# A change to a kernel

A Trainium2 kernel in raw Bass. Each change is traced through the code before it is run; then its result is given, and at the end why.

## The inputs

From the reference program:

~~~python
D_MODEL = 2048
BATCH = 1
SEQ = 256
DEPTH = 2
HEAD_DIM = 128
N_SB_HEADS = D_MODEL // (2 * HEAD_DIM)
N_FOX_HEADS = D_MODEL // (2 * HEAD_DIM)
SB_WIDTH = N_SB_HEADS * HEAD_DIM
FOX_WIDTH = N_FOX_HEADS * HEAD_DIM
IN_WIDTH = 3 * SB_WIDTH + 3 * FOX_WIDTH + N_FOX_HEADS
N_MLA_HEADS = 16
Q_LORA_RANK = 512
KV_LORA_RANK = 512
QK_NOPE_DIM = 128
QK_ROPE_DIM = 64
QK_HEAD_DIM = QK_NOPE_DIM + QK_ROPE_DIM
V_HEAD_DIM = 128
DOWN_WIDTH = Q_LORA_RANK + KV_LORA_RANK + QK_ROPE_DIM
D_FF = 4 * D_MODEL
BLOCK_Q = 128
ROPE_THETA = 10000.0
EPS = 1e-6
FORGET_BIAS_CENTER = 3.0
N_EVEN = (DEPTH + 1) // 2
N_ODD = DEPTH // 2
kernel_name = "hybrid_stickbreak_fox_mla_sqrelu"
_drawn_inputs = setup_inputs
def setup_inputs(seed: int = 0) -> dict:
    key = jax.random.key(seed)
    ks = jax.random.split(key, 24)
    def dense(k, shape, fan_in):
        return jax.random.normal(k, shape, jnp.float32) * (fan_in ** -0.5)
    def gain(k, shape):
        return 1.0 + 0.02 * jax.random.normal(k, shape, jnp.float32)
    x = jax.random.normal(ks[0], (BATCH, SEQ, D_MODEL), jnp.float32)
    offsets = jax.random.randint(ks[1], (BATCH, 1), 0, 2048, dtype=jnp.int32)
    positions = offsets + jnp.arange(SEQ, dtype=jnp.int32)[None, :]
    return {
        "x": x,
        "positions": positions,
        "ln_mix_g": gain(ks[2], (DEPTH, D_MODEL)),
        "ln_mlp_g": gain(ks[3], (DEPTH, D_MODEL)),
        "sf_w_in": dense(ks[4], (N_EVEN, D_MODEL, IN_WIDTH), D_MODEL),
        "sf_b_f": FORGET_BIAS_CENTER + 0.1 * jax.random.normal(ks[5], (N_EVEN, N_FOX_HEADS), jnp.float32),
        "fox_q_g": gain(ks[6], (N_EVEN, HEAD_DIM)),
        "fox_k_g": gain(ks[7], (N_EVEN, HEAD_DIM)),
        "sf_w_o": dense(ks[8], (N_EVEN, SB_WIDTH + FOX_WIDTH, D_MODEL), SB_WIDTH + FOX_WIDTH),
        "mla_w_down": dense(ks[9], (N_ODD, D_MODEL, DOWN_WIDTH), D_MODEL),
        "mla_q_a_g": gain(ks[10], (N_ODD, Q_LORA_RANK)),
        "mla_kv_a_g": gain(ks[11], (N_ODD, KV_LORA_RANK)),
        "mla_w_uq": dense(ks[12], (N_ODD, Q_LORA_RANK, N_MLA_HEADS * QK_HEAD_DIM), Q_LORA_RANK),
        "mla_w_ukv": dense(ks[13], (N_ODD, KV_LORA_RANK, N_MLA_HEADS * (QK_NOPE_DIM + V_HEAD_DIM)), KV_LORA_RANK),
        "mla_q_g": gain(ks[14], (N_ODD, QK_HEAD_DIM)),
        "mla_k_g": gain(ks[15], (N_ODD, QK_HEAD_DIM)),
        "mla_w_o": dense(ks[16], (N_ODD, N_MLA_HEADS * V_HEAD_DIM, D_MODEL), N_MLA_HEADS * V_HEAD_DIM),
        "mlp_w_up": dense(ks[17], (DEPTH, D_MODEL, D_FF), D_MODEL),
        "mlp_w_down": dense(ks[18], (DEPTH, D_FF, D_MODEL), D_FF),
    }
def setup_inputs(seed=0):
    import zlib
    import numpy as np
    out = dict(_drawn_inputs(seed))
    spreads = {}
    factors = {'ln_mix_g': 3.981,
     'sf_b_f': 40.848,
     'fox_q_g': 8.0,
     'fox_k_g': 8.0,
     'mla_q_a_g': 8.0,
     'mla_kv_a_g': 8.0,
     'mla_q_g': 8.0,
     'mla_k_g': 8.0}
    for name, (base, spread) in spreads.items():
        noise = np.random.default_rng([zlib.crc32(name.encode()), seed]).standard_normal(out[name].shape)
        drawn = base * np.exp(spread * noise) if base else spread * noise
        out[name] = __import__('jax').numpy.asarray(drawn.astype(out[name].dtype))
    for name, factor in factors.items():
        out[name] = (out[name] * factor).astype(out[name].dtype)
    return out
~~~

## The kernel

This version passes the check below. Parts that the changes do not touch are left out, as marked.

~~~python
from contextlib import ExitStack
import math
import numpy as np
import concourse.bass as bass
from concourse import mybir
F32 = mybir.dt.float32
F32R = mybir.dt.float32r
I32 = mybir.dt.int32
ALU = mybir.AluOpType
ACT = mybir.ActivationFunctionType
AX_X = mybir.AxisListType.X
P = 128
T = 256
TT = T // P
D = 2048
KT = D // P
HD = 128
NHG = 8
# ... lines 19 to 21 left out
NOPE, ROPE = 128, 64
# ... lines 23 to 29 left out
N = 512
AHEAD = 4
SLOTS = 4
COL_GROUPS = ((0, 1), (2, 3))
GROUPS = 4
def plan_chunks():
    def full(matrix, col, width=N, k_tiles=KT):
        return [(matrix, 4, 4 * P * l, col, width) for l in range(k_tiles // 4)]
    first = []
    for g in range(GROUPS):
        if g == 2:
            first.append(("f", "narrow", [("w_in", KT, 0, 6 * NHG * HD, NHG)]))
        for j, what in enumerate("qkv"):
# ... lines 43 to 45 left out
    second = [("ckv", "rows", full("w_down", RANK)),
              ("cq", "rows", full("w_down", 0)),
              ("kpe", "narrow", [("w_down", KT, 0, 2 * RANK, ROPE)])]
# ... lines 49 to 61 left out
def pieces_of(chunks, start):
    out, n = {}, start
    for _, _, loads in chunks:
        for _, kts, _, _, width in loads:
# ... lines 66 to 69 left out
def shape_of(n):
    return SHAPES.get(n, (2, N))
def chunk_starts(chunks, start):
    out, n = {}, start
    for name, _, loads in chunks:
        out[name] = n
        n += 2 * len(loads)
    return out
AT0, AT1 = chunk_starts(MIX0, P_MIX0), chunk_starts(MIX1, P_MIX1)
ROWS0 = {c[0]: n for n, c in enumerate(x for x in MIX0 if x[1] != "cols")}
ROWS1 = {c[0]: n + len(ROWS0) for n, c in enumerate(x for x in MIX1 if x[1] != "cols")}
UP0, UP1 = 0, 4 * NB
ADDED_WO0, ADDED_MLP0, ADDED_WO1, ADDED_MLP1 = 0, 4, 4 + 4 * NB, 8 + 4 * NB
# ... lines 83 to 88 stand in the diff
def out_bank(c):
    return 2 * ((c + 1) % 2)
def up_set(c):
    return (c + 1) % 2
def plan_steps():
    plan = {}
    def at(n, *steps):
        plan.setdefault(n, []).extend(steps)
# ... lines 97 to 104 left out
        at(base[g] + 20, ("turn", 4 * g + 2))
        at(base[g] + 22, ("turn", 4 * g + 3))
    o = AT0["o0"]
    for e in range(4):
        at(o + e + 2, ("probs", 12 + e))
    for e in range(4):
        at(min(o + e + 3, o + 5), ("out", 12 + e))
# ... lines 112 to 118 stand in the diff
    at(9, ("first_r", 0))
    at(10, ("rows", "q0"))
    at(11, ("angles", 0))
    at(13, ("sines", 0))
    for o in (AT0["o0"], AT1["o0"]):
        for c in range(3):
            at(o + 8 * (c + 1) + 2, ("turn_x", c))
# ... lines 126 to 155 left out
                pass
            elif kind == "rows":
                at(at_[name] + 2 * len(loads) - 1, ("rows", name))
            elif kind == "narrow":
                at(at_[name] + 1, ("narrow", name))
                at(at_[name] + 2, ("rows", name))
    for n in (AT0["o0"] - 1, AT0["o0"] + 5, AT1["o0"] - 1, AT1["o0"] + 5):
# ... lines 163 to 169 stand in the diff
def steps_after(n):
    return STEPS.get(n, [])
def build(nc, x, positions, ln_mix_g, ln_mlp_g, sf_w_in, sf_b_f, fox_q_g, fox_k_g, sf_w_o,
          mla_w_down, mla_q_a_g, mla_kv_a_g, mla_w_uq, mla_w_ukv, mla_q_g, mla_k_g, mla_w_o,
          mlp_w_up, mlp_w_down, out):
    matrices = {"w_in": sf_w_in[0], "w_o": sf_w_o[0], "w_down": mla_w_down[0], "w_ukv": mla_w_ukv[0],
                "w_uq": mla_w_uq[0], "mla_w_o": mla_w_o[0]}
    with ExitStack() as ctx:
        def sb(name, shape, dt=F32):
            return ctx.enter_context(nc.sbuf_tensor(name, shape, dt))
        def sem(name):
            return ctx.enter_context(nc.semaphore(name))
        x_tok = sb("x_tok", [P, TT, D])
        h = sb("h", [P, KT, 2, T], F32R)
        a = sb("a", [P, KT, 2, T], F32R)
# ... lines 185 to 228 left out
        o_buf = nat[:, 1, :, T:2 * T]
# ... lines 230 to 239 left out
        s_buf = nat[:, 0].rearrange("p s (k t) -> p (s k) t", t=T)
        y_buf = nat[:, 1].rearrange("p s (k t) -> p (s k) t", t=T)
        zm, e0, sp, w_t = (lambda b: heads[:, b], heads[:, 2], lambda b: heads[:, 3 + b], lambda b: heads[:, 5 + b])
        def out_on_pool(n):
            return 16 <= n < 30
        def latent_tile(k):
# ... lines 246 to 255 stand in the diff
        pieces_used = sem("pieces_used")
        r_ready = sem("r_ready")
        rows_read, cols_read = sem("rows_read"), sem("cols_read")
        right_read = sem("right_read")
        consts = sem("consts")
        const_step = sem("const_step")
# ... lines 262 to 273 left out
        turned, turn_read = sem("turned"), sem("turn_read")
# ... lines 275 to 283 left out
        out_done, out_hi, out_ready = sem("out_done"), sem("out_hi"), sem("out_ready")
        out_copied = sem("out_copied")
# ... lines 286 to 302 left out
        def half_piece(n, which):
            kts, width = shape_of(n)
            if narrow(n):
                return narrow_piece(n)[:, :, which]
            return halves[:, n % SLOTS, which, 0:flat(kts, width)]
# ... lines 308 to 312 left out
        def _(sp_):
            def free_slot(load, extra=0):
                if load >= SLOTS:
                    sp_.wait_ge(lo_done, 2 * load - 2 * SLOTS + 2 + 2 * extra)
                    if not isinstance(extra, int):
                        sp_.nop()
            def straight(chunks, load):
                for _, _, loads in chunks:
                    for matrix, kts, row, col, width in loads:
# ... lines 322 to 339 stand in the diff
                            sp_.dma_start(pos_i[:], positions[0].rearrange("(s p) -> p s", p=P),
                                          allow_slow_non_contiguous=True).then_inc(pos_loaded, 16)
                            for dst, src in ((rope_g[:, 0, :], mla_q_g[0, NOPE:QKD]),
                                             (rope_g[:, 1, :], mla_k_g[0, NOPE:QKD]), (b_f[:], sf_b_f[0])):
                                sp_.dma_start(dst, src.partition_broadcast(P)).then_inc(vecs_loaded, 16)
            def mlp(layer, load0):
                w_up, w_down = mlp_w_up[layer], mlp_w_down[layer]
                with sp_.Fori(0, NB) as b:
                    for c in range(8):
                        for l in range(4):
                            load = load0 + 4 * c + l
                            free_slot(load, 32 * b)
                            dst = raw[:, load % SLOTS].rearrange("p (k n) -> p k n", k=4)
                            if c < 4:
                                src = w_up[4 * P * l:4 * P * (l + 1), bass.ds(b * D + c * N, N)]
                            else:
                                src = w_down[bass.ds(b * D + 4 * P * l, 4 * P), (c - 4) * N:(c - 3) * N]
                            sp_.dma_start(dst, src.rearrange("(k p) n -> p k n", p=P))\
                               .then_inc(raw_loaded[load % SLOTS], 16)
            def load_x(s):
                cols = slice(s * T, (s + 1) * T)
                sp_.dma_start(x_tok[:, :, cols], x[0, :, cols].rearrange("(s p) n -> p s n", p=P))\
                   .then_inc(x_loaded[s], 16)
            load_x(0)
# ... lines 364 to 368 left out
            for c in range(3):
                cols = slice(c * N, (c + 1) * N)
                sp_.wait_ge(x_added, final + c + 1)
                sp_.dma_start(out[0, :, cols].rearrange("(s p) n -> p s n", p=P), x_tok[:, :, cols])\
                   .then_inc(out_stored, 16)
            sp_.wait_ge(x_half, 1)
            sp_.dma_start(out[0, 0:P, 3 * N:], x_tok[:, 0, 3 * N:]).then_inc(out_stored, 16)
            sp_.wait_ge(x_added, final + 4)
            sp_.dma_start(out[0, P:T, 3 * N:], x_tok[:, 1, 3 * N:]).then_inc(out_stored, 16)
            sp_.wait_ge(out_stored, 80)
        @block.gpsimd
        def _(pool):
# ... lines 381 to 398 left out
            for c in (0, 2 * P):
                pool.affine_select(out=sb_mask[:, c:c + P], in_=sb_mask[:, c:c + P], compare_op=ALU.is_gt,
                                   fill=NEG, base=0, pattern=[[1, P]], channel_multiplier=-1)
                last = pool.affine_select(out=sm_mask[:, c:c + P], in_=sm_mask[:, c:c + P], compare_op=ALU.is_ge,
                                          fill=NEG, base=0, pattern=[[-1, P]], channel_multiplier=1)
            last.then_inc(consts, 1)
# ... lines 405 to 417 left out
            def split_out(n):
                pool.wait_ge(out_copied, n - 15)
                mine(pool.tensor_copy(a[:, n % KT, 0], o_buf[:, n % 2]))
                pool.tensor_tensor(a[:, n % KT, 1], o_buf[:, n % 2], a[:, n % KT, 0].bitcast(F32), ALU.subtract)\
                    .then_inc(out_ready, 1)
# ... lines 423 to 447 left out
                split_out(n)
        @block.scalar
        def _(act):
            own_steps = [0]
            def own(ins):
                own_steps[0] += 1
# ... lines 454 to 462 stand in the diff
                nc.scalar.copy(half_piece(n, 0), raw_piece(n)).then_inc(hi_done, 1)
            powers = [0]
            def power(m):
                powers[0] += 1
                act.wait_ge(rows_stat, powers[0])
                own(nc.scalar.activation(st[:, 3, 0:m], st[:, 1, 0:m], ACT.Ln))
# ... lines 469 to 471 left out
            def square_x(tt):
                for s in range(FIRST):
# ... lines 474 to 482 left out
            def h_rounded(norm, c, bank):
                act.wait_ge(x_turned, 4 * norm - 4 + c + 1)
                for i in range(4):
                    k = 4 * c + i
                    col = GAIN_COL[norm] + k
                    ins = nc.scalar.activation(h[:, k, 0], psum[:, bank + i // 2, (i % 2) * T:(i % 2 + 1) * T], ACT.Copy,
# ... lines 489 to 494 left out
            def first_x(s):
                act.wait_ge(first_turned, s + 1)
                for i in range(2):
                    k = 2 * s + i
                    ins = nc.scalar.activation(h[:, k, 0], psum[:, 4 + s % 4, i * T:(i + 1) * T], ACT.Copy,
                                               scale=gains[:, k:k + 1])
                ins.then_inc(first_hi, 1)
            act.wait_ge(gains_ready, 1)
            first_x(0)
            split_hi(0)
# ... lines 505 to 511 stand in the diff
                return nc.scalar.activation(dst, src, ACT.Copy, scale=scale)
            def square_rows(pairs):
                for src, junk, total, scale in pairs:
                    ins = nc.scalar.activation(junk, src, ACT.Square, accum_out=total,
                                               **({} if scale is None else {"scale": scale}))
                ins.then_inc(squared, 1)
            def narrow_copy(name, last_piece, no):
                act.wait_ge(pieces_used, last_piece + 1)
                width = shape_of(last_piece)[1]
                nc.scalar.copy(narrow_t[0:2 * width], psum[0:2 * width, rows_bank(no)]).then_inc(narrow_out, 1)
            def rows(name, last_piece, no):
                if name in ("f", "kpe"):
                    act.wait_ge(narrow_done, 1 + (name == "kpe"))
                    act.wait_ge(r_ready, 1 + (name == "kpe"))
                    for tt in range(TT):
                        dst, width = (fl[:, 0, tt], NHG) if name == "f" else (kpe[:, tt], ROPE)
                        ins = evict(dst, psum[:, rows_bank(no) + 1, tt * width:(tt + 1) * width], r_tok[:, tt:tt + 1])
                else:
                    ins = wide_rows(name, last_piece, no)
                ins.then_inc(rows_read, 1)
                if name == "uq7":
                    act.wait_ge(rows_read, no + 1)
# ... lines 534 to 546 left out
            def wide_rows(name, last_piece, no):
                act.wait_ge(pieces_used, last_piece + 1)
                act.wait_ge(r_ready, 1 + (no >= len(ROWS0)))
                banks = [psum[:, rows_bank(no) + tt] for tt in range(TT)]
# ... lines 551 to 580 left out
            def turn(t):
                if t < 16:
                    act.wait_ge(turned, t + 1)
                    g, what, half = t // 4, (t % 4) // 2, t % 2
                    dst = (qT, kT)[what][:, g % 2, 2 * half:2 * half + 2]
                    scale = ((SB_SCALE, None), (q_gain[:, 0:1], gains[:, 65:66]))[g // 2][what]
                    evict(dst, TURN.rearrange("p (h t) -> p h t", h=2), scale).then_inc(turn_read, 1)
            def turn_c(n):
                act.wait_ge(c_turned, n + 1)
                for i in range(2):
                    k = 2 * n + i
                    col = (70 if n < 2 else 66) + k % 4
                    ins = nc.scalar.activation(latent_tile(k)[:, 0], psum[:, 7 - n % 2, i * T:(i + 1) * T], ACT.Copy,
                                               scale=gains[:, col:col + 1])
                ins.then_inc(c_hi, 1)
            def scores(n):
                b = n % 2
                if n < NHG:
                    act.wait_ge(scores_read, n + 1)
                    own(nc.scalar.activation(e0, zm(b), ACT.Abs))
                    own(nc.scalar.activation(w_t(b), e0, ACT.Exp, scale=-1.0))
                    nc.scalar.activation(e0, w_t(b), ACT.Ln, bias=1.0).then_inc(exp_done, 1)
# ... lines 603 to 608 left out
            def probs(n):
                b = n % 2
                if n < NHG:
                    act.wait_ge(probs_read, n + 1)
                    nc.scalar.activation(w_t(b), zm(b), ACT.Exp).then_inc(probs_t, 1)
                else:
                    act.wait_ge(probs_turned, n + 1)
                    nc.scalar.copy(w_t(b), PROBS[:, 0:3 * P]).then_inc(probs_t, 1)
# ... lines 617 to 627 stand in the diff
            def mixer(chunks, start, rows_no, norm):
                n = start
                for name, kind, loads in chunks:
                    for j in range(2 * len(loads)):
# ... lines 632 to 637 stand in the diff
                                else:
                                    turned_x(norm, arg, out_bank(arg))
                            elif what == "rows":
                                rows(arg, n, rows_no[arg])
                            elif what == "narrow":
                                narrow_copy(arg, n, rows_no[arg])
                            elif what == "first_r":
                                power(TT)
                            elif what == "square_x":
                                square_x(arg)
                            elif what == "first_x":
                                first_x(arg)
# ... lines 650 to 657 left out
                            else:
                                {"turn": turn, "turn_c": turn_c, "scores": scores, "probs": probs,
                                 "out": head_out}[what](arg)
                        n += 1
            def mlp_block(layer, b0, blk):
                base = (P_MLP0, P_MLP1)[layer] + 64 * b0
                for c in range(4):
                    for j in range(7):
                        split_hi(base + 8 * c + j + AHEAD, 64 * blk)
# ... lines 667 to 669 left out
                    split_hi(base + 8 * c + 7 + AHEAD, 64 * blk)
                    act.wait_ge(y_done, (UP0, UP1)[layer] + 4 * b0 + c + 1 + 4 * blk)
                    nc.scalar.copy(a[:, 4 * c:4 * c + 4, 0, :], y_buf).then_inc(y_hi, 1)
                for c in range(4):
                    for j in range(8):
                        n = base + 32 + 8 * c + j + AHEAD
                        if n < P_END:
                            split_hi(n, 64 * blk)
# ... lines 678 to 689 left out
        def _(dve):
# ... lines 691 to 696 left out
            def split_lo(n, extra=0):
                dve.wait_ge(hi_done, n + 1 + extra)
                v.tensor_tensor(half_piece(n, 1), raw_piece(n), half_piece(n, 0).bitcast(F32), ALU.subtract)\
                 .then_inc(lo_done, 1)
# ... lines 701 to 709 left out
            def h_split(norm, c, bank):
                dve.wait_ge(h_hi, 4 * norm - 4 + c + 1)
                for i in range(4):
                    k = 4 * c + i
                    col = GAIN_COL[norm] + k
                    ins = v.scalar_tensor_tensor(out=h[:, k, 1], in0=psum[:, bank + i // 2, (i % 2) * T:(i % 2 + 1) * T],
                                                 scalar=gains[:, col:col + 1], in1=h[:, k, 0].bitcast(F32),
                                                 op0=ALU.mult, op1=ALU.subtract)
# ... lines 718 to 744 left out
            v.tensor_copy(gains[:, 0:32], psum[:, 7, 0:32]).then_inc(gains_ready, 1)
            dve.wait_ge(gains_ready, 1)
            def other_gains():
                dve.wait_ge(gains_turned, 2)
                own(v.tensor_copy(gains[:, 32:76], psum[:, 7, 0:44]))
                v.tensor_scalar(q_gain[:, 0:1], gains[:, 64:65], SB_SCALE, None, ALU.mult)
                v.tensor_scalar(q_gain[:, 1:2], gains[:, 74:75], MLA_SCALE, None, ALU.mult).then_inc(gains_ready, 1)
            def first_x(s):
                dve.wait_ge(first_hi, s + 1)
                for i in range(2):
                    k = 2 * s + i
                    ins = v.scalar_tensor_tensor(out=h[:, k, 1], in0=psum[:, 4 + s % 4, i * T:(i + 1) * T],
                                                 scalar=gains[:, k:k + 1], in1=h[:, k, 0].bitcast(F32),
                                                 op0=ALU.mult, op1=ALU.subtract)
                ins.then_inc(first_split, 1)
            first_x(0)
            split_lo(0)
# ... lines 762 to 768 stand in the diff
                for i, scale in ((0, MLA_SCALE), (1, 1.0)):
                    g1 = rope_g[:, i, 0:HALF].unsqueeze(1).broadcast_to([P, TT, HALF])
                    g2 = rope_g[:, i, HALF:ROPE].unsqueeze(1).broadcast_to([P, TT, HALF])
                    for dst, j, s, g in ((rope_c[:, i, :, 0:HALF], 1, scale, g1), (rope_c[:, i, :, HALF:ROPE], 1, scale, g2),
                                         (rope_s[:, i, :, 0:HALF], 0, -scale, g2), (rope_s[:, i, :, HALF:ROPE], 0, scale, g1)):
                        ins = v.scalar_tensor_tensor(out=dst, in0=trig[:, j], scalar=s, in1=g, op0=ALU.mult, op1=ALU.mult)
                ins.then_inc(rope_ready, 1)
# ... lines 776 to 782 left out
            def rows(name, no):
                if name == "f":
                    dve.wait_ge(rows_read, no + 1)
# ... lines 786 to 789 left out
                    v.scalar_tensor_tensor(out=log_f[:], in0=fl[:, 1], scalar=0.0, in1=fl[:, 2],
                                           op0=ALU.min, op1=ALU.subtract).then_inc(logf_ready, 1)
                elif name in ("q2", "k2", "q3", "k3"):
# ... lines 793 to 795 left out
                    dve.wait_ge(rows_read, no + 1)
# ... lines 797 to 801 left out
                elif name in ("ckv", "cq"):
# ... lines 803 to 806 left out
                    dve.wait_ge(rows_read, no + 1)
# ... lines 808 to 811 left out
                elif name == "kpe":
                    dve.wait_ge(rows_read, no + 1)
# ... lines 814 to 819 left out
                elif name[:2] == "uq":
# ... lines 821 to 829 left out
                    dve.wait_ge(rows_read, no + 1)
# ... lines 831 to 837 left out
            def turn(t):
                dve.wait_ge(turned, t + 1)
                g, what = (t - 16) // 3, (t - 16) % 3
                src = TURN.rearrange("p (h t) -> p h t", h=2)
                if what == 2:
                    v.tensor_copy(rT1[:, g % 2], src[:, 0])
                    for e in range(2):
                        own_rows = slice(e * ROPE, (e + 1) * ROPE)
                        ins = v.tensor_copy(kr_pad[own_rows, g % 2, e], src[own_rows, 1])
                else:
                    ins = v.tensor_scalar((kT1, qT1)[what][:, g % 2], src, (gains[:, 75:76], q_gain[:, 1:2])[what], None,
                                          ALU.mult)
                ins.then_inc(turn_read, 1)
            def turn_c(n):
                dve.wait_ge(c_hi, n + 1)
                for i in range(2):
# ... lines 854 to 856 left out
                    ins = v.scalar_tensor_tensor(out=tile[:, 1], in0=psum[:, 7 - n % 2, i * T:(i + 1) * T],
                                                 scalar=gains[:, col:col + 1], in1=tile[:, 0].bitcast(F32),
                                                 op0=ALU.mult, op1=ALU.subtract)
                ins.then_inc(c_ready, 1)
            def scores(n, piece):
                b = n % 2
                dve.wait_ge(scores_done, n + 1)
                if n < NHG:
                    v.tensor_tensor(zm(b), SCORES[:, 0:3 * P], sb_mask[:], ALU.add).then_inc(scores_read, 1)
                    dve.wait_ge(scores_read, n + 1)
                    split_lo(piece)
# ... lines 868 to 870 left out
                else:
# ... lines 872 to 878 left out
                    split_lo(piece)
# ... lines 880 to 882 left out
                    v.tensor_scalar(sp(b)[:, P:3 * P], sp(b)[:, P:3 * P], row_inv[:, b, 1:2], None, ALU.mult)\
                     .then_inc(probs_ready, 1)
            def probs(n):
                if n < NHG:
                    b = n % 2
                    dve.wait_ge(probs_turned, n + 1)
                    v.tensor_tensor(zm(b), zm(b), PROBS[:, 0:3 * P], ALU.subtract).then_inc(probs_read, 1)
# ... lines 890 to 896 stand in the diff
                for name, kind, loads in chunks:
                    for j in range(2 * len(loads)):
                        fill = any(what == "scores" for what, _ in steps_after(n))
                        if kind == "cols" and j == 2 * len(loads) - 1:
                            c = int(name[1])
                            dve.wait_ge(pieces_used, n + 1)
                            for tt in range(TT):
                                xc = x_tok[:, tt, c * N:(c + 1) * N]
                                ins = v.tensor_tensor(xc, xc, psum[:, out_bank(c) + tt], ALU.add)
                            ins.then_inc(x_added, 1)
                        for what, arg in steps_after(n):
# ... lines 908 to 913 stand in the diff
                                rows(arg, rows_no[arg])
                            elif what == "turn_x":
                                if arg == 3:
                                    h_split(norm - 1, 3, DOWN_BANK[3])
                                else:
                                    h_split(norm, arg, out_bank(arg))
                            elif what == "first_x":
                                first_x(arg)
# ... lines 922 to 931 left out
                            elif what == "turn":
                                if arg >= 16:
                                    turn(arg)
                            elif what not in ("narrow", "square_x"):
                                {"turn_c": turn_c, "probs": probs, "out": head_out}[what](arg)
# ... lines 937 to 942 left out
            def mlp_block(layer, b0, blk):
                base = (P_MLP0, P_MLP1)[layer] + 64 * b0
                up0 = (UP0, UP1)[layer] + 4 * b0
                for c in range(4):
                    for j in range(7):
                        split_lo(base + 8 * c + j + AHEAD, 64 * blk)
# ... lines 949 to 954 left out
                    v.tensor_tensor(s_buf, psum[:, bank:bank + 4, 0:T], s_buf, ALU.add).then_inc(cols_read, 1)
# ... lines 956 to 958 left out
                    split_lo(base + 8 * c + 7 + AHEAD, 64 * blk)
                    dve.wait_ge(y_hi, up0 + c + 1 + 4 * blk)
                    v.tensor_tensor(a[:, 4 * c:4 * c + 4, 1, :], y_buf, a[:, 4 * c:4 * c + 4, 0, :].bitcast(F32),
                                    ALU.subtract).then_inc(split_done, 1)
                for c in range(4):
                    for j in range(8):
                        n = base + 32 + 8 * c + j + AHEAD
                        if j == 7:
                            final = layer == 1 and b0 == NB - 1 and c == 3
                            for tt in range(TT):
                                if final and tt == 0:
                                    dve.wait_ge(half_summed, 1)
                                else:
                                    dve.wait_ge(pieces_used, base + 32 + 8 * c + 8 + 64 * blk)
                                xc = x_tok[:, tt, c * N:(c + 1) * N]
                                ins = v.scalar_tensor_tensor(out=xc, in0=psum[:, DOWN_BANK[c] + tt],
# ... lines 975 to 979 left out
                        if n < P_END:
                            split_lo(n, 64 * blk)
# ... lines 982 to 995 left out
        def _(pe):
            mm = nc.tensor.matmul
            def piece_rows(n, kt0, total_kts, bank0, src):
                kts, width = shape_of(n)
                hi = half_piece(n, 0).rearrange("p (k n) -> p k n", k=kts)
                lo = half_piece(n, 1).rearrange("p (k n) -> p k n", k=kts)
                for i in range(kts):
                    k = kt0 + i
                    for tt in range(TT):
                        bank = psum[:, bank0 + tt, 0:width]
                        x_hi = src(k, 0)[:, tt * P:(tt + 1) * P]
                        x_lo = src(k, 1)[:, tt * P:(tt + 1) * P]
                        mm(bank, x_hi, hi[:, i], start=(k == 0), stop=False)
                        mm(bank, x_hi, lo[:, i], start=False, stop=False)
                        last = mm(bank, x_lo, hi[:, i], start=False, stop=(k == total_kts - 1))
                return last
            def last_piece(n, kt0, bank0, src):
                hi = half_piece(n, 0).rearrange("p (k n) -> p k n", k=2)
                lo = half_piece(n, 1).rearrange("p (k n) -> p k n", k=2)
                for tt in range(TT):
                    for i in range(2):
                        x_hi, x_lo = (src(kt0 + i, s)[:, tt * P:(tt + 1) * P] for s in range(2))
                        mm(psum[:, bank0 + tt], x_hi, hi[:, i], start=False, stop=False)
                        mm(psum[:, bank0 + tt], x_hi, lo[:, i], start=False, stop=False)
# ... lines 1020 to 1025 stand in the diff
                    k = kt0 + i
                    w = narrow_piece(n)[:, i].rearrange("p w n -> p (w n)")
                    last = mm(psum[0:w.shape[1], rows_bank(no)], w, h[:, k].rearrange("p s t -> p (s t)"),
                              start=(k == 0), stop=(k == KT - 1))
                return last
            def narrow_back(name, no):
                width = NHG if name == "f" else ROPE
                pe.wait_ge(narrow_out, 1 + (name == "kpe"))
                terms = [(s, w) for s in range(2) for w in range(2)]
                for tt in range(TT):
                    for s, w in terms:
                        ins = mm(psum[:, rows_bank(no) + 1, tt * width:(tt + 1) * width],
                                 narrow_t[0:2 * width, s * T + tt * P:s * T + (tt + 1) * P],
# ... lines 1039 to 1041 left out
            def piece_cols(n, j, set_, src):
                for i in range(2):
                    k = 2 * j + i
                    for group in COL_GROUPS:
                        for which in ((0, 1) if k == 0 else (1, 0)):
                            for m in group:
                                bank = psum[:, 4 * set_ + m]
                                cols = slice(i * N + m * P, i * N + (m + 1) * P)
                                if which == 0:
                                    last = mm(bank, half_piece(n, 0)[:, cols], src[:, k].rearrange("p s t -> p (s t)"),
                                              start=(k == 0), stop=(k == KT - 1))
                                else:
                                    last = mm(bank[:, T:2 * T], half_piece(n, 1)[:, cols], src[:, k, 0],
                                              start=False, stop=False)
                return last
            pe.wait_ge(consts, 1)
            pe.wait_ge(gain0_loaded, 16)
            nc.tensor.transpose(psum[:, 7, 0:32], gain_in[0], ident[0:32, 0:32]).then_inc(gains_turned, 1)
            def turn_x(c, bank):
                for i in range(4):
                    k = 4 * c + i
                    for tt in range(TT):
                        col = (i % 2) * T + tt * P
                        ins = nc.tensor.transpose(psum[:, bank + i // 2, col:col + P],
                                                  x_tok[:, tt, k * P:(k + 1) * P], ident[:])
                ins.then_inc(x_turned, 1)
            def first_x(s):
                pe.wait_ge(x_loaded[s], 16)
                if s == 3:
                    pe.wait_ge(gains_ready, 1)
                elif s >= 4:
                    pe.wait_ge(first_split, s - 3)
                for i in range(2):
                    k = 2 * s + i
                    for tt in range(TT):
                        ins = nc.tensor.transpose(psum[:, 4 + s % 4, i * T + tt * P:i * T + (tt + 1) * P],
                                                  x_tok[:, tt, k * P:(k + 1) * P], ident[:])
                ins.then_inc(first_turned, 1)
            first_x(0)
            first_x(1)
            def other_gains():
                pe.wait_ge(gains_loaded, 16 * len(gain_rows))
                pe.wait_ge(first_split, FIRST)
                nc.tensor.transpose(psum[:, 7, 0:44], gain_in[1], ident[0:44, 0:44]).then_inc(gains_turned, 1)
            def turn(t):
# ... lines 1087 to 1101 left out
                if t:
                    pe.wait_ge(turn_read, t)
                for i, s in enumerate(srcs):
                    ins = nc.tensor.transpose(TURN[:, i * P:(i + 1) * P], s, ident[:])
                ins.then_inc(turned, 1)
            def turn_c(n):
# ... lines 1108 to 1111 left out
                for i in range(2):
                    for tt in range(TT):
                        k = 2 * (n % 2) + i
                        ins = nc.tensor.transpose(psum[:, 7 - n % 2, i * T + tt * P:i * T + (tt + 1) * P],
                                                  w[:, tt, k * P:(k + 1) * P], ident[:])
                ins.then_inc(c_turned, 1)
            def scores(n):
                if n:
                    pe.wait_ge(scores_read, n)
                if n < 16:
                    g, e = n // 4, n % 4
                    pe.wait_ge(turn_read, 4 * g + 4)
                    q, k = qT[:, g % 2, e], kT[:, g % 2, e]
                else:
                    g, e = (n - 16) // 2, n % 2
                    pe.wait_ge(turn_read, 16 + 3 * g + 3)
                    q, k = qT1[:, g % 2, e], kT1[:, g % 2, e]
                    qr, kr = rT1[:, g % 2], kr_pad[:, g % 2, e]
                if n < NHG:
                    mm(SCORES[:, 0:2 * P], k[:, 0:P], q, start=True, stop=True)
                    mm(SCORES[:, 2 * P:3 * P], k[:, P:T], q[:, P:T], start=True, stop=True).then_inc(scores_done, 1)
                    return
                first, second = SCORES[:, 0:P], SCORES[:, P:3 * P]
                if n < 16:
# ... lines 1136 to 1138 left out
                    mm(first, q[:, 0:P], k[:, 0:P], start=True, stop=False)
                    mm(first, d[:, 0], gt, start=False, stop=True)
                    mm(second, q[:, P:T], k, start=True, stop=False)
                    mm(second[:, 0:P], log_f[:, 0, n - NHG:n - NHG + 1].broadcast_to([P, P]), gt, start=False, stop=False)
                    mm(second, d[:, 1], ones_gt[:], start=False, stop=True).then_inc(scores_done, 1)
                else:
                    mm(first, q[:, 0:P], k[:, 0:P], start=True, stop=False)
                    mm(first, qr[:, 0:P], kr[:, 0:P], start=False, stop=True)
                    mm(second, q[:, P:T], k, start=True, stop=False)
                    mm(second, qr[:, P:T], kr, start=False, stop=True).then_inc(scores_done, 1)
            def probs(n):
# ... lines 1150 to 1153 left out
                if n < NHG:
                    mm(PROBS[:, 0:3 * P], tri_ge[:], sp(b), start=True, stop=False)
                    mm(PROBS[:, P:2 * P], ones[:], sp(b)[:, 2 * P:3 * P], start=False, stop=True)\
                        .then_inc(probs_turned, 1)
                else:
                    for i in range(3):
                        ins = nc.tensor.transpose(PROBS[:, i * P:(i + 1) * P], sp(b)[:, i * P:(i + 1) * P], ident[:])
                    ins.then_inc(probs_turned, 1)
# ... lines 1162 to 1171 stand in the diff
                    vs = [v_tok[:, g % 2, tt, e * HD:(e + 1) * HD] for tt in range(TT)]
# ... lines 1173 to 1180 stand in the diff
                    count = 2 * len(loads)
                    latent = name[:2] in ("uk", "uq")
                    total = 4 if latent else KT
                    if kind != "cols":
                        no = rows_no[name]
                        if no >= 2:
                            pe.wait_ge(rows_read, no - 1)
                        if name == "ckv":
                            pe.wait_ge(split_done, splits0 + 3)
                    else:
                        c = int(name[1])
                        if c < 2:
                            pe.wait_ge(rows_read, (len(ROWS0) if heads0 == 0 else len(ROWS0) + len(ROWS1)) - 1 + c)
                        else:
# ... lines 1195 to 1200 stand in the diff
                                pe.wait_ge(out_ready, heads0 + 2 * j + 2)
                            last = piece_rows(n, j * kts, total, out_bank(c), lambda k, s: a[:, k, s])
                        elif latent:
                            src = 0 if name[:3] == "ukv" else 4
                            pe.wait_ge(c_ready, 2 if src == 0 else 4)
                            last = piece_rows(n, j * kts, total, rows_bank(no), lambda k, s, src=src: latent_tile(src + k)[:, s])
                        else:
                            if norm == 1:
                                pe.wait_ge(first_split, min(FIRST, kts * (j + 1) // 2))
                            else:
                                pe.wait_ge(split_done, splits0 + min(4, (kts * (j + 1) + 3) // 4))
                            if kind == "rows":
                                last = piece_rows(n, j * kts, total, rows_bank(no), lambda k, s: h[:, k, s])
                            else:
                                last = piece_narrow(n, j * kts, no)
                        last.then_inc(pieces_used, 1)
                        for what, arg in steps_after(n):
                            if what == "turn_x":
                                if arg == 3:
                                    pe.wait_ge(x_added, NORM_ADDED[norm - 1] + 4)
                                    turn_x(3, DOWN_BANK[3])
                                else:
                                    pe.wait_ge(x_added, NORM_ADDED[norm] + arg + 1)
                                    turn_x(arg, out_bank(arg))
                            elif what == "first_x":
                                first_x(arg)
                            elif what == "gains":
                                other_gains()
                            elif what == "rows" and arg in ("f", "kpe"):
                                narrow_back(arg, rows_no[arg])
                            elif what in ("turn", "turn_c", "scores", "probs", "out"):
                                {"turn": turn, "turn_c": turn_c, "scores": scores, "probs": probs,
                                 "out": head_out}[what](arg)
                        n += 1
            def mlp_block(layer, b0, blk):
# ... lines 1236 to 1239 left out
                for c in range(4):
# ... lines 1241 to 1244 left out
                    for j in range(8):
                        n = base + 8 * c + j
                        pe.wait_ge(lo_done, n + 1 + 64 * blk)
                        if b0 == 0 and c == 0:
                            pe.wait_ge(split_done, splits0 - 4 + j // 2 + 1)
                        last = piece_cols(n, j, up_set(c), h)
                        last.then_inc(pieces_used, 1)
# ... lines 1252 to 1254 left out
                for c in range(4):
                    if c in (0, 2):
                        pe.wait_ge(cols_read, up0 + 3 + c // 2 + 4 * blk)
                    for j in range(8):
                        n = base + 32 + 8 * c + j
                        pe.wait_ge(lo_done, n + 1 + 64 * blk)
                        if c == 0:
                            pe.wait_ge(split_done, splits0 + j // 2 + 1 + 4 * blk)
                        if n == P_END - 1:
                            last = last_piece(n, 2 * j, DOWN_BANK[c], lambda k, s: a[:, k, s])
                        else:
                            last = piece_rows(n, 2 * j, KT, DOWN_BANK[c], lambda k, s: a[:, k, s])
                        last.then_inc(pieces_used, 1)
# ... lines 1268 to 1283 left out
def kernel(**inputs):
# ... lines 1285 to 1294 left out
    out = nc.dram_tensor("out_x", (1, T, D), F32, kind="ExternalOutput").ap()
# ... lines 1296 to 1298 left out
~~~

## The check

Each version is built for the chip and then run in the instruction-level simulator with its race detector on. The run must end, and the outputs must be finite and agree with the reference within bounds. A version can fail by a data race, a semaphore race, a deadlock, NaN or inf, wrong values, a read of memory that it has not written, or a refusal by the build. The simulator fills memory that was never written with NaN and refuses most reads of bytes that still belong to an earlier tile.

## Change 1, to the kernel above

~~~diff
--- before.py
+++ after.py
@@ -83,6 +83,7 @@
 DOWN_BANK = (4, 6, 0, 2)
 GAIN_COL = (0, 32, 16, 48)
 FIRST = KT // 2
+HALVED = 3
 NORM_ADDED = (0, ADDED_WO0, ADDED_MLP0 + 4 * (NB - 1), ADDED_WO1)
 def rows_bank(no):
     return 2 * ((no if no < len(ROWS0) else no - len(ROWS0)) % 2)
@@ -112,7 +113,8 @@
     for e in range(4):
         at(o + e, ("scores", 12 + e))
     for s in range(2, FIRST):
-        at(s - 2, ("first_x", s))
+        at(s - 2, ("first_x", s), ("split_first", s + 1))
+    at(6, ("split_first", 9), ("split_first", 10))
     at(6, ("gains", 0))
     at(7, ("square_x", 0))
     at(8, ("square_x", 1))
@@ -163,7 +165,7 @@
         at(n, ("split", 0))
     plan[AT1["o0"] - 1].sort(key=lambda step: ("turn", "rows", "probs", "split").index(step[0]))
     for n in [*range(P_MIX0, P_MLP0), *range(P_MIX1, P_MLP1)]:
-        if not any(what == "split" for what, _ in plan.get(n, [])):
+        if n >= FIRST - 1 and not any(what == "split" for what, _ in plan.get(n, [])):
             plan.setdefault(n, []).insert(0, ("split", 0))
     return plan
 STEPS = plan_steps()
@@ -246,10 +248,12 @@
             return a[:, 12 + k] if k < 4 else h[:, k]
         psum = ctx.enter_context(nc.psum_tensor("psum", [P, 8, N], F32))
         SCORES, PROBS, OUT, TURN = psum[:, 4], psum[:, 5], psum[:, 6], psum[:, 7]
+        def out_half(n):
+            return OUT[:, (n % 2) * T:(n % 2 + 1) * T]
         raw_loaded = [sem(f"raw_loaded{i}") for i in range(SLOTS)]
         x_loaded = [sem(f"x_loaded{s}") for s in range(FIRST)]
         first_turned, first_hi, first_split = sem("first_turned"), sem("first_hi"), sem("first_split")
-        first_loaded = sem("first_loaded")
+        first_loaded = [sem(f"first_loaded{i}") for i in range(HALVED)]
         gain0_loaded = sem("gain0_loaded")
         pos_loaded, gains_loaded, vecs_loaded = sem("pos_loaded"), sem("gains_loaded"), sem("vecs_loaded")
         hi_done, lo_done = sem("hi_done"), sem("lo_done")
@@ -322,18 +326,16 @@
                         free_slot(load)
                         dst = raw[:, load % SLOTS, 0:kts * width].rearrange("p (k n) -> p k n", k=kts)
                         src = matrices[matrix][row:row + kts * P, col:col + width].rearrange("(k p) n -> p k n", p=P)
-                        if load == 0:
-                            sp_.dma_start(dst[:, 0:2], src[:, 0:2]).then_inc(first_loaded, 16)
-                            load_x(1)
-                            sp_.dma_start(dst[:, 2:4], src[:, 2:4]).then_inc(raw_loaded[0], 16)
-                            load_x(2)
-                            load_x(3)
+                        if load < HALVED:
+                            sp_.dma_start(dst[:, 0:2], src[:, 0:2]).then_inc(first_loaded[load], 16)
+                            load_x(2 * load + 1)
+                            sp_.dma_start(dst[:, 2:4], src[:, 2:4]).then_inc(raw_loaded[load], 16)
+                            load_x(2 * load + 2)
                         else:
                             sp_.dma_start(dst, src).then_inc(raw_loaded[load % SLOTS], 16)
                         load += 1
-                        if load in (2, 3):
-                            load_x(2 * load)
-                            load_x(2 * load + 1)
+                        if load == HALVED:
+                            load_x(FIRST - 1)
                         if load == 4:
                             for src, first, count in gain_rows:
                                 sp_.dma_start(gain_in[1][first:first + count], src).then_inc(gains_loaded, 16)
@@ -454,9 +456,9 @@
                 ins.then_inc(act_step, 1)
                 act.wait_ge(act_step, own_steps[0])
             def split_hi(n, extra=0):
-                if n == 0:
-                    act.wait_ge(first_loaded, 16)
-                elif n % 2 == 0 or n == 1:
+                if n < 2 * HALVED and n % 2 == 0:
+                    act.wait_ge(first_loaded[n // 2], 16)
+                elif n % 2 == 0 or n < 2 * HALVED:
                     act.wait_ge(raw_loaded[(n // 2) % SLOTS], 16 * (n // 2 // SLOTS + 1) + 16 // (2 * SLOTS) * extra)
                 if n >= SLOTS:
                     act.wait_ge(pieces_used, n - SLOTS + 1 + extra)
@@ -505,7 +507,6 @@
             first_x(1)
             split_hi(1)
             split_hi(2)
-            split_hi(3)
             def evict(dst, src, scale=None):
                 if scale is None:
                     return nc.scalar.copy(dst, src)
@@ -617,11 +618,11 @@
             def head_out(n):
                 act.wait_ge(out_done, n + 1)
                 if not out_on_pool(n):
-                    nc.scalar.copy(a[:, n % KT, 0], OUT[:, 0:T]).then_inc(out_hi, 1)
+                    nc.scalar.copy(a[:, n % KT, 0], out_half(n)).then_inc(out_hi, 1)
                 else:
                     if n >= 18:
                         act.wait_ge(out_ready, n - 1)
-                    nc.scalar.copy(o_buf[:, n % 2], OUT[:, 0:T]).then_inc(out_copied, 1)
+                    nc.scalar.copy(o_buf[:, n % 2], out_half(n)).then_inc(out_copied, 1)
             def right_half(set_, end):
                 act.wait_ge(pieces_used, end)
                 nc.scalar.copy(s_buf, psum[:, 4 * set_:4 * set_ + 4, T:2 * T]).then_inc(right_read, 1)
@@ -632,6 +633,8 @@
                         for what, arg in steps_after(n):
                             if what == "split":
                                 split_hi(n + AHEAD)
+                            elif what == "split_first":
+                                split_hi(arg)
                             elif what == "turn_x":
                                 if arg == 3:
                                     turned_x(norm - 1, 3, DOWN_BANK[3])
@@ -762,7 +765,6 @@
             first_x(1)
             split_lo(1)
             split_lo(2)
-            split_lo(3)
             def rope_tables():
                 dve.wait_ge(trig_done, 1)
                 dve.wait_ge(vecs_loaded, 16 * 3)
@@ -890,7 +892,9 @@
             def head_out(n):
                 if not out_on_pool(n):
                     dve.wait_ge(out_hi, n + 1 if n < 16 else n - 13)
-                    v.tensor_tensor(a[:, n % KT, 1], OUT[:, 0:T], a[:, n % KT, 0].bitcast(F32), ALU.subtract)\
+                    if n == 30:
+                        dve.wait_ge(out_ready, 30)
+                    v.tensor_tensor(a[:, n % KT, 1], out_half(n), a[:, n % KT, 0].bitcast(F32), ALU.subtract)\
                      .then_inc(out_ready, 1)
             def mixer(chunks, start, rows_no, norm):
                 n = start
@@ -908,6 +912,8 @@
                             if what == "split":
                                 if not fill:
                                     split_lo(n + AHEAD)
+                            elif what == "split_first":
+                                split_lo(arg)
                             elif what == "scores":
                                 scores(arg, n + AHEAD)
                             elif what == "rows":
@@ -1020,6 +1026,22 @@
                         last = mm(psum[:, bank0 + tt], x_lo, hi[:, i], start=False, stop=(i == 1))
                     if tt == 0:
                         last.then_inc(half_summed, 1)
+                return last
+            def first_piece(bank0):
+                pe.wait_ge(first_hi, 1)
+                pe.wait_ge(hi_done, 1)
+                hi, lo = (half_piece(0, w).rearrange("p (k n) -> p k n", k=2) for w in range(2))
+                for k in range(2):
+                    for tt in range(TT):
+                        mm(psum[:, bank0 + tt], h[:, k, 0, tt * P:(tt + 1) * P], hi[:, k], start=(k == 0), stop=False)
+                pe.wait_ge(first_split, 1)
+                for k in range(2):
+                    for tt in range(TT):
+                        mm(psum[:, bank0 + tt], h[:, k, 1, tt * P:(tt + 1) * P], hi[:, k], start=False, stop=False)
+                pe.wait_ge(lo_done, 1)
+                for k in range(2):
+                    for tt in range(TT):
+                        last = mm(psum[:, bank0 + tt], h[:, k, 0, tt * P:(tt + 1) * P], lo[:, k], start=False, stop=False)
                 return last
             def piece_narrow(n, kt0, no):
                 for i in range(shape_of(n)[0]):
@@ -1162,10 +1184,10 @@
             def head_out(n):
                 b = n % 2
                 pe.wait_ge(probs_t, n + 1)
-                if n and out_on_pool(n - 1):
-                    pe.wait_ge(out_copied, n - 16)
-                elif n:
-                    pe.wait_ge(out_ready, n)
+                if n >= 2 and out_on_pool(n - 2):
+                    pe.wait_ge(out_copied, n - 17)
+                elif n >= 2:
+                    pe.wait_ge(out_ready, n - 1)
                 if n < 16:
                     g, e = n // 4, n % 4
                     pe.wait_ge(rows_read, ROWS0[f"v{g}"] + 1)
@@ -1173,8 +1195,8 @@
                 else:
                     g, e = (n - 16) // 2, n % 2
                     vs = [kv_tok[:, g % 3, tt, e, 1] for tt in range(TT)]
-                mm(OUT[:, 0:T], vs[0], w_t(b)[:, 0:2 * P], start=True, stop=False)
-                mm(OUT[:, P:T], vs[1], w_t(b)[:, 2 * P:3 * P], start=False, stop=True).then_inc(out_done, 1)
+                mm(out_half(n), vs[0], w_t(b)[:, 0:2 * P], start=True, stop=False)
+                mm(out_half(n)[:, P:T], vs[1], w_t(b)[:, 2 * P:3 * P], start=False, stop=True).then_inc(out_done, 1)
             def mixer(chunks, start, rows_no, splits0, heads0, norm):
                 n = start
                 for name, kind, loads in chunks:
@@ -1195,6 +1217,11 @@
                             pe.wait_ge(split_done, splits0 + 4 + c - 1)
                     for j in range(count):
                         kts, _ = shape_of(n)
+                        if n == 0:
+                            first_piece(rows_bank(no)).then_inc(pieces_used, 1)
+                            first_x(2)
+                            n += 1
+                            continue
                         pe.wait_ge(lo_done, n + 1)
                         if kind == "cols":
                             if c == 0:
~~~

### Trace

1. Hunks in order.
   - `HALVED = 3`.
   - The plan gains `split_first` steps at n=0..6 and `split` is kept to n >= 7.
   - `out_half(n)` names columns (n%2)*256 onward of PSUM bank 6.
   - `first_loaded` becomes three semaphores.
   - SP halves loads 0..2 and reorders `load_x`.
   - ACT `split_hi` waits change and `split_hi(3)` leaves the prologue.
   - ACT `head_out` reads `out_half`, and ACT `mixer` gains `split_first`.
   - DVE loses `split_lo(3)`, reads `out_half`, waits `out_ready` 30 at n == 30, and gains `split_first`.
   - PE gains `first_piece`.
   - PE `head_out` waits one head further back and writes `out_half`.
   - PE `mixer` handles n == 0 apart.

2. Is every piece split once, in order? The prologue does 0, 1, 2. `at(s - 2, ..., ("split_first", s + 1))` gives 3..8 at n=0..5. n=6 gives 9 and 10, and n=7 resumes with `split_hi(n + AHEAD)` = 11. ACT and DVE both follow this order, so `hi_done >= n + 1` still names piece n. PE has no branch for `split_first` and skips it. The sequence has no gap.

3. Do the split waits deadlock? `split_hi(8)` at step 5 waits `pieces_used >= 5`, and piece 4 needs `lo_done` 5, made at step 1. `split_hi(10)` at step 6 waits `pieces_used >= 7`. Piece 6 needs `lo_done` 7, from `split_lo(6)` at step 3, and `first_split` 7, from first_x(6) at step 4. PE issues first_x(6) after piece 4. DVE's `gains` step follows splits 9 and 10, and PE reaches `other_gains` after piece 6 without needing them. No cycle appears.

4. Are the halved loads counted right? Load 0 puts 16 on `first_loaded[0]` and 16 on `raw_loaded[0]`; loads 1 and 2 likewise. Pieces 0, 2, 4 wait `first_loaded[n // 2]` 16; pieces 1, 3, 5 wait `raw_loaded[n // 2]` 16. Piece 6 waits `raw_loaded[3]` 16, and piece 8 waits `raw_loaded[0]` 32, met by load 4. Each DMA that can be in flight together has its own semaphore here. x parts go 0, then 1, 2, then 3, 4, then 5, 6, then 7 when load becomes 3: all eight, once each. Load 4 reuses slot 0 after `lo_done` 2, so both halves have been read.

5. Does `first_piece` read anything unwritten? Hi terms need `h[:, 0..1, 0]`, covered by `first_hi` 1, and `half_piece(0, 0)`, covered by `hi_done` 1. Low x needs `first_split` 1, low weights `lo_done` 1. Banks are rows_bank(0) = 0 and 1. Each takes `start=True` at k=0 in the first pass only, and all later passes accumulate. Piece 1 has kt0=2, so its start is False. The six terms per tile pair match `piece_rows`. `first_x(2)` is the only PE step printed at n=0, and it is issued before `continue`. The values hold.

6. Are the `out_ready` increments still ordered? DVE gives 0..15, Pool 16..29, DVE 30..31. At n == 30 DVE waits `out_ready` 30, so both Pool increments in doubt come first. For head 16, layer 0's `cols` pieces wait up to `out_ready` 16 (c=0, j=7) before layer 1 begins. Head 17 on PE waits 16 and head 18 waits `out_copied` 1. This closes.

7. Does one head's `start=True` harm the other half? By the Trainium skill's PSUM page it clears the bits of the whole 2 KiB bank but not the data. Matmuls complete in program order, so head n-1's two matmuls are done when head n's first runs. The values in the other half survive.

8. Are PE's write of head n and the reads of head n-1 separated? `OUT` is `psum[:, 6]`, 512 fp32 = 2 KiB, one bank. Columns 0:256 and 256:512 are both halves of that bank over all 128 partitions. Formerly `pe.wait_ge(out_ready, n)` held PE until head n-1 had been read by ACT and DVE. Now it is `pe.wait_ge(out_ready, n - 1)`, which covers head n-2 only.

9. Could another wait order them? Run the end of layer 0: at o+5 the plan holds probs 15, out 14, out 15. ACT runs probs(15), copy of head 14, copy of head 15. PE runs out(14), then out(15). Out(15) waits `probs_t` 16, given by ACT's probs(15), which stands before the copy of head 14, and `out_ready` 14, which is head 13's. V rows wait `rows_read`, which long precedes. On PE, nothing before out(15)'s matmuls waits on head 14's `out_hi` or on `out_ready` 15.

10. So after `out_done` 15, ACT copies bank 6 columns 0:256, then DVE subtracts from them, while PE may write columns 256:512. The Trainium skill's PSUM page says a TensorE write and a ScalarE or VectorE read in one bank and quadrant collide even on disjoint columns, and that guarding goes by bank, not address. Head 14's matmuls must finish before the copy, and out(15) stands right behind them, so the overlap is near certain.

11. Do middle heads meet it too? At o+4 PE's out(13) waits `probs_t` 14 and `out_ready` 12. ACT's probs(13) precedes its out(12), so head 12's reads are not covered. Piece o+4 waits `out_ready` 10 only. PE probs(14) has left-out waits, so this pair is less sure than step 9's. In layer 1, `out_copied >= n - 17` likewise covers only head n-2's copy.

12. Weighing: the load, split and first-piece changes close at their waits. The one open access is PE writing a half of bank 6 while ACT or DVE reads the other half, with no semaphore between them. The forecast is a PSUM bank conflict, first possible among the heads of layer 0. What stays uncertain is whether the detector judges by bank or by bytes, since the bytes are disjoint.

Verdict before the run: it fails with a data race (chance of passing: 27 in 100).

### Result

The version failed with a data race.

~~~text
PsumBankConflict: PSUM bank conflict (core 0): PE WRITE(psum) and the earlier Activation READ(psum) both use PSUM bank 6, partitions 0-31, and nothing orders them: the earlier instruction is Activation instruction #279 and engine PE is only synchronized with Activation instructions through #278.
Prior Instruction I-1709 : ACT TensorCopy wait:S[out_done]>=13 out=[dt.float32r@a_set+6144:[[8192, 128], [1, 256]]] in=[dt.float32@psum_set+3072:[[4096, 128], [1, 256]]]  update:S[out_hi]++1
Current Instruction I-8260 :  PE Matmult wait:S[rows_read]>=13 out=[dt.float32@psum_set+3328:[[4096, 128], [1, 256]]] in=[dt.float32@heads_set+2304:[[2688, 128], [1, 256]], dt.float32@mix_set+5248:[[8192, 128], [1, 128]]] start_tensor_calc=True stop_tensor_calc=False tile_size=(128, 128) tile_position=(0, 0) 
~~~

## Trying a fix

Steps 8 and 11 found this fault. The prior ACT copy waits `out_done` 13, hence head 12; PE's write at 3328 = 3072 + 256 is head 13's, behind `out_ready` 12. As long as both halves share bank 6, a repair must order PE's write of head n against head n-1's readers; here PE is put after them.

~~~diff
--- before.py
+++ after.py
@@ -1185,8 +1185,8 @@
                 b = n % 2
                 pe.wait_ge(probs_t, n + 1)
-                if n >= 2 and out_on_pool(n - 2):
-                    pe.wait_ge(out_copied, n - 17)
-                elif n >= 2:
-                    pe.wait_ge(out_ready, n - 1)
+                if n and out_on_pool(n - 1):
+                    pe.wait_ge(out_copied, n - 16)
+                elif n:
+                    pe.wait_ge(out_ready, n)
                 if n < 16:
                     g, e = n // 4, n % 4
~~~

PE now writes head n only after head n-1's reads: `out_ready` n covers ACT and DVE, `out_copied` n - 16 covers ACT's copy for Pool. The halves, `first_piece` and the halved loads stay. These waits closed before the change, and the kept `out_ready` 30 wait on DVE needs only Pool's split of head 29, which follows its copy. The remaining risk is a fault later than head 13 that the stop hid. Chance of passing: 90 in 100.

The patched version passed the check.

The run confirms that the restored waits end the conflict on bank 6; the patched version was not run on a chip. It cures the fault by ordering PE's write after head n-1's reads. It gives up the overlap of PE's write with head n-1's reads, so `out_half` serves no purpose now. Keeping that overlap needs a second bank, and every other use of that bank must be ordered against the heads too. The kept `out_ready` 30 wait was not tested alone.

## Why change 1 failed

The deciding rule, from the Trainium skill's PSUM page, is that two engines conflict by bank × quadrant, disjoint columns included. Before the change, `pe.wait_ge(out_ready, n)`, and `out_copied` n - 16 after a Pool head, kept PE behind the last reader. A chip would be harmed wherever the accesses overlap: error 1004 and wrong data read. Not run there.

The trace in hindsight. Step 8 decided it: `pe.wait_ge(out_ready, n - 1)` "covers head n-2 only", while both halves are one 2 KiB bank. Step 10 supplied the rule on disjoint columns.

Step 11 traced the reported pair, heads 12 and 13. It called the pair "less sure" because the waits of PE probs are left out; the message shows that they do not cover the copy. Heads 14 and 15 from step 9 come later and were not reported.

The result settles step 12's doubt: the checker judges by bank. The lines that steps 2 to 6 cleared stand in the patched version, except PE's `head_out` waits in step 6, which the patch replaced.

To carry over. When a change splits one PSUM bank between successive results and loosens the writer's wait, check that every access by another engine to the other half is still ordered before or after the write: the unit is bank × quadrant, not columns.
